# RG-LRU block: per-tile square and sqrt pipeline between ScalarE and VectorE, regrouped activations, and modulation section 9 moved into the last block

A Trainium2 kernel in raw Bass, reviewed for correctness before it was run.

## The reference

~~~python
import jax, jax.numpy as jnp
from jax import lax
import numpy as np
D_MODEL = 1024
BATCH = 1
SEQ = 512
DEPTH = 2
GRID_W = 64
CTX_LEN = 256
N_MIXERS = 2
GLA_HEADS = 4
GLA_DK = D_MODEL // 2
GLA_DV = D_MODEL
GLA_HEAD_K = GLA_DK // GLA_HEADS
GLA_HEAD_V = GLA_DV // GLA_HEADS
GLA_GATE_RANK = 16
GLA_TAU = 16.0
GLA_CHUNK = 64
LRU_WIDTH = D_MODEL
LRU_BLOCKS = 4
LRU_BLOCK = LRU_WIDTH // LRU_BLOCKS
LRU_C = 8.0
CONV_W = 4
CONV_LEFT = 2
FFN_HIDDEN = -(-8 * D_MODEL // (3 * 256)) * 256
EPS = 1e-6
kernel_name = "hybrid_gla_rglru_prefix_dit"
def rmsnorm(x, g):
    xf = x.astype(jnp.float32)
    y = xf * lax.rsqrt(jnp.mean(xf * xf, axis=-1, keepdims=True) + EPS)
    return (y * g.astype(jnp.float32)).astype(x.dtype)
def swiglu(h, w1, w3, w2):
    return (jax.nn.silu(h @ w1) * (h @ w3)) @ w2
def _heads(t, n):
    B, L, F = t.shape
    return t.reshape(B, L, n, F // n).transpose(0, 2, 1, 3)
def _flip_if(t, rev, axis):
    return jnp.flip(t, axis=axis) if rev else t
def gla_chunked(q, k, v, log_a, s0):
    B, H, L, dk = q.shape
    dv = v.shape[-1]
    C = GLA_CHUNK
    N = L // C
    q = q.reshape(B, H, N, C, dk)
    k = k.reshape(B, H, N, C, dk)
    v = v.reshape(B, H, N, C, dv)
    b = jnp.cumsum(log_a.reshape(B, H, N, C, dk), axis=3)
    b_last = b[:, :, :, -1:, :]
    q_dec = q * jnp.exp(b)
    k_inv = k * jnp.exp(-b)
    k_to_end = k * jnp.exp(b_last - b)
    mask = jnp.tril(jnp.ones((C, C), dtype=bool))
    att = jnp.where(mask, jnp.einsum('bhnik,bhnjk->bhnij', q_dec, k_inv), 0.0)
    o_intra = jnp.einsum('bhnij,bhnjv->bhniv', att, v)
    u = jnp.einsum('bhnck,bhncv->bhnkv', k_to_end, v)
    decay = jnp.exp(b_last[:, :, :, 0, :])
    def step(s, inp):
        d, uu = inp
        return d[..., None] * s + uu, s
    s_final, s_prev = lax.scan(step, s0, (jnp.moveaxis(decay, 2, 0), jnp.moveaxis(u, 2, 0)))
    s_prev = jnp.moveaxis(s_prev, 0, 2)
    o_inter = jnp.einsum('bhnck,bhnkv->bhncv', q_dec, s_prev)
    return (o_intra + o_inter).reshape(B, H, L, dv), s_final
def gla_mixer(h_c, h_l, w_in, gw1, gw2, gb, hn_g, w_out, need_ctx):
    f32 = jnp.float32
    B = h_l.shape[0]
    def project(h):
        z = h @ w_in
        q, k, v, g = jnp.split(z, [GLA_DK, 2 * GLA_DK, 2 * GLA_DK + GLA_DV], axis=-1)
        q = _heads(q, GLA_HEADS).astype(f32) * (GLA_HEAD_K ** -0.5)
        return q, _heads(k, GLA_HEADS).astype(f32), _heads(v, GLA_HEADS).astype(f32), g
    def log_gate(h, d):
        z = (h @ gw1[d]) @ gw2[d] + gb[d]
        return _heads(jax.nn.log_sigmoid(z.astype(f32)) / GLA_TAU, GLA_HEADS)
    qc, kc, vc, gc = project(h_c)
    ql, kl, vl, gl = project(h_l)
    s0 = jnp.zeros((B, GLA_HEADS, GLA_HEAD_K, GLA_HEAD_V), f32)
    outs_c, outs_l = [], []
    for d in range(2):
        rev = d == 1
        oc, s_ctx = gla_chunked(_flip_if(qc, rev, 2), _flip_if(kc, rev, 2), _flip_if(vc, rev, 2),
                                _flip_if(log_gate(h_c, d), rev, 2), s0)
        ol, _ = gla_chunked(_flip_if(ql, rev, 2), _flip_if(kl, rev, 2), _flip_if(vl, rev, 2),
                            _flip_if(log_gate(h_l, d), rev, 2), s_ctx)
        outs_c.append(_flip_if(oc, rev, 2))
        outs_l.append(_flip_if(ol, rev, 2))
    def finish(o, g, h):
        Bh, H, L, dv = o.shape
        o = rmsnorm(o, hn_g).transpose(0, 2, 1, 3).reshape(Bh, L, H * dv)
        return ((o * jax.nn.silu(g.astype(f32))) @ w_out).astype(h.dtype)
    y_l = finish(outs_l[0] + outs_l[1], gl, h_l)
    y_c = finish(outs_c[0] + outs_c[1], gc, h_c) if need_ctx else None
    return y_c, y_l
def conv_centred(u, w, b):
    L = u.shape[1]
    up = jnp.pad(u, ((0, 0), (CONV_LEFT, CONV_W - 1 - CONV_LEFT), (0, 0)))
    y = b
    for j in range(CONV_W):
        y = y + up[:, j:j + L, :] * w[j]
    return y
def rglru_coeffs(u, wa, ba, wx, bx, lam):
    B, L, W = u.shape
    ub = u.reshape(B, L, LRU_BLOCKS, LRU_BLOCK)
    r = jax.nn.sigmoid(jnp.einsum('blgi,gij->blgj', ub, wa).reshape(B, L, W) + ba)
    i = jax.nn.sigmoid(jnp.einsum('blgi,gij->blgj', ub, wx).reshape(B, L, W) + bx)
    log_a = -LRU_C * r * jax.nn.softplus(-lam.astype(jnp.float32))
    a = jnp.exp(log_a)
    return a, jnp.sqrt(-jnp.expm1(2.0 * log_a)) * (i * u)
def linear_scan(a, b, h0):
    b = b.at[:, 0].add(a[:, 0] * h0)
    def comb(left, right):
        a1, b1 = left
        a2, b2 = right
        return a1 * a2, a2 * b1 + b2
    _, h = lax.associative_scan(comb, (a, b), axis=1)
    return h
def rglru_mixer(h_c, h_l, w_in, conv_w, conv_b, ga_w, ga_b, gx_w, gx_b, lam, w_out, need_ctx):
    f32 = jnp.float32
    B = h_l.shape[0]
    def branches(h):
        z = h @ w_in
        y, u = jnp.split(z, 2, axis=-1)
        return jax.nn.gelu(y.astype(f32)), conv_centred(u, conv_w, conv_b).astype(f32)
    yc, uc = branches(h_c)
    yl, ul = branches(h_l)
    h0 = jnp.zeros((B, LRU_WIDTH), f32)
    hs_c, hs_l = [], []
    for d in range(2):
        rev = d == 1
        a, b = rglru_coeffs(_flip_if(uc, rev, 1), ga_w[d], ga_b[d], gx_w[d], gx_b[d], lam[d])
        hc = linear_scan(a, b, h0)
        a, b = rglru_coeffs(_flip_if(ul, rev, 1), ga_w[d], ga_b[d], gx_w[d], gx_b[d], lam[d])
        hl = linear_scan(a, b, hc[:, -1])
        hs_c.append(_flip_if(hc, rev, 1))
        hs_l.append(_flip_if(hl, rev, 1))
    y_l = (((hs_l[0] + hs_l[1]) * yl) @ w_out).astype(h_l.dtype)
    y_c = (((hs_c[0] + hs_c[1]) * yc) @ w_out).astype(h_c.dtype) if need_ctx else None
    return y_c, y_l
def setup_inputs(seed: int = 0) -> dict:
    key = jax.random.key(seed)
    ks = list(jax.random.split(key, 32))
    n_gla = (DEPTH + 1) // 2
    n_lru = DEPTH // 2
    D = D_MODEL
    nrm = lambda k, shape, s: jax.random.normal(k, shape, jnp.float32) * s
    u_a = jax.random.uniform(ks[21], (n_lru, 2, LRU_WIDTH), jnp.float32, 0.9, 0.999)
    s_root = u_a ** (1.0 / LRU_C)
    return {
        'x': nrm(ks[0], (BATCH, SEQ, D), 1.0),
        'c': nrm(ks[1], (BATCH, D), 1.0),
        'ctx': nrm(ks[2], (BATCH, CTX_LEN, D), 1.0),
        'c_ctx': nrm(ks[3], (D,), 1.0),
        'norm_mix_g': 1.0 + nrm(ks[4], (DEPTH, D), 0.1),
        'norm_ffn_g': 1.0 + nrm(ks[5], (DEPTH, D), 0.1),
        'w_mod': nrm(ks[6], (DEPTH, D, 6 * D), D ** -0.5),
        'b_mod': nrm(ks[7], (DEPTH, 6 * D), 0.02),
        'gla_w_in': nrm(ks[8], (n_gla, D, 2 * GLA_DK + 2 * GLA_DV), D ** -0.5),
        'gla_gate_w1': nrm(ks[9], (n_gla, 2, D, GLA_GATE_RANK), D ** -0.5),
        'gla_gate_w2': nrm(ks[10], (n_gla, 2, GLA_GATE_RANK, GLA_DK), GLA_GATE_RANK ** -0.5),
        'gla_gate_b': nrm(ks[11], (n_gla, 2, GLA_DK), 0.5),
        'gla_head_norm_g': 1.0 + nrm(ks[12], (n_gla, GLA_HEAD_V), 0.1),
        'gla_w_out': nrm(ks[13], (n_gla, GLA_DV, D), GLA_DV ** -0.5),
        'lru_w_in': nrm(ks[14], (n_lru, D, 2 * LRU_WIDTH), D ** -0.5),
        'lru_conv_w': nrm(ks[15], (n_lru, CONV_W, LRU_WIDTH), CONV_W ** -0.5),
        'lru_conv_b': nrm(ks[16], (n_lru, LRU_WIDTH), 0.02),
        'lru_gate_a_w': nrm(ks[17], (n_lru, 2, LRU_BLOCKS, LRU_BLOCK, LRU_BLOCK), LRU_BLOCK ** -0.5),
        'lru_gate_a_b': nrm(ks[18], (n_lru, 2, LRU_WIDTH), 0.1),
        'lru_gate_x_w': nrm(ks[19], (n_lru, 2, LRU_BLOCKS, LRU_BLOCK, LRU_BLOCK), LRU_BLOCK ** -0.5),
        'lru_gate_x_b': nrm(ks[20], (n_lru, 2, LRU_WIDTH), 0.1),
        'lru_lambda': jnp.log(s_root) - jnp.log1p(-s_root),
        'lru_w_out': nrm(ks[22], (n_lru, LRU_WIDTH, D), LRU_WIDTH ** -0.5),
        'ffn_w1': nrm(ks[23], (DEPTH, D, FFN_HIDDEN), D ** -0.5),
        'ffn_w3': nrm(ks[24], (DEPTH, D, FFN_HIDDEN), D ** -0.5),
        'ffn_w2': nrm(ks[25], (DEPTH, FFN_HIDDEN, D), FFN_HIDDEN ** -0.5),
        'final_norm_g': 1.0 + nrm(ks[26], (D,), 0.1),
    }
def reference(x, c, ctx, c_ctx, norm_mix_g, norm_ffn_g, w_mod, b_mod,
              gla_w_in, gla_gate_w1, gla_gate_w2, gla_gate_b, gla_head_norm_g, gla_w_out,
              lru_w_in, lru_conv_w, lru_conv_b, lru_gate_a_w, lru_gate_a_b, lru_gate_x_w,
              lru_gate_x_b, lru_lambda, lru_w_out, ffn_w1, ffn_w3, ffn_w2, final_norm_g):
    B, S, D = x.shape
    rows = S // GRID_W
    def to_col(t):
        return t.reshape(B, rows, GRID_W, D).transpose(0, 2, 1, 3).reshape(B, S, D)
    def from_col(t):
        return t.reshape(B, GRID_W, rows, D).transpose(0, 2, 1, 3).reshape(B, S, D)
    h_ctx = ctx
    for i in range(DEPTH):
        last = i == DEPTH - 1
        j = i // N_MIXERS
        m_l = (jax.nn.silu(c) @ w_mod[i] + b_mod[i])[:, None, :]
        m_c = (jax.nn.silu(c_ctx) @ w_mod[i] + b_mod[i])[None, None, :]
        sh1, sc1, g1, sh2, sc2, g2 = jnp.split(m_l, 6, axis=-1)
        csh1, csc1, cg1, csh2, csc2, cg2 = jnp.split(m_c, 6, axis=-1)
        a_l = rmsnorm(x, norm_mix_g[i]) * (1.0 + sc1) + sh1
        a_c = rmsnorm(h_ctx, norm_mix_g[i]) * (1.0 + csc1) + csh1
        if i % N_MIXERS == 0:
            y_c, y_l = gla_mixer(a_c, a_l, gla_w_in[j], gla_gate_w1[j], gla_gate_w2[j], gla_gate_b[j],
                                 gla_head_norm_g[j], gla_w_out[j], not last)
        else:
            y_c, y_lc = rglru_mixer(a_c, to_col(a_l), lru_w_in[j], lru_conv_w[j], lru_conv_b[j],
                                    lru_gate_a_w[j], lru_gate_a_b[j], lru_gate_x_w[j], lru_gate_x_b[j],
                                    lru_lambda[j], lru_w_out[j], not last)
            y_l = from_col(y_lc)
        x = x + g1 * y_l
        f_l = rmsnorm(x, norm_ffn_g[i]) * (1.0 + sc2) + sh2
        x = x + g2 * swiglu(f_l, ffn_w1[i], ffn_w3[i], ffn_w2[i])
        if not last:
            h_ctx = h_ctx + cg1 * y_c
            f_c = rmsnorm(h_ctx, norm_ffn_g[i]) * (1.0 + csc2) + csh2
            h_ctx = h_ctx + cg2 * swiglu(f_c, ffn_w1[i], ffn_w3[i], ffn_w2[i])
    return rmsnorm(x, final_norm_g)
_drawn_inputs = setup_inputs
def setup_inputs(seed=0):
    import zlib
    import numpy as np
    out = dict(_drawn_inputs(seed))
    spreads = {}
    factors = {'lru_gate_a_b': 4.921}
    for name, (base, spread) in spreads.items():
        noise = np.random.default_rng([zlib.crc32(name.encode()), seed]).standard_normal(out[name].shape)
        drawn = base * np.exp(spread * noise) if base else spread * noise
        out[name] = __import__('jax').numpy.asarray(drawn.astype(out[name].dtype))
    for name, factor in factors.items():
        out[name] = (out[name] * factor).astype(out[name].dtype)
    return out
~~~

## The kernel before

This version passed the check below.

Parts that the change does not touch are left out, as marked.

~~~python
from contextlib import ExitStack, contextmanager
import concourse.bass as bass
from concourse import mybir
P = 128
F32 = mybir.dt.float32
F32R = mybir.dt.float32r
BF16 = mybir.dt.bfloat16
I32 = mybir.dt.int32
ALU = mybir.AluOpType
ACT = mybir.ActivationFunctionType
LAT, CTX = 512, 256
TOK = LAT + CTX
D = 1024
KT = D // P
HEADS = 4
CHUNK = 64
NCH = TOK // CHUNK
TT = TOK // P
TAU = 16.0
RANK = 16
EPS = 1e-6
GRID_W = 64
ROWS = LAT // GRID_W
FFN = 2816
FT = FFN // P
FFN_PARTS = [(0, 8), (8, 8), (16, 6)]
CONV_W = 4
LRU_C = 8.0
DK_SCALE = float(P) ** -0.5
BOTH = [(0, 0, LAT), (1, LAT, CTX)]
ONLY_LAT = [(0, 0, LAT)]
Q_TURN = 0
Q_STAT = [[4, 58], [0, 0]]
Q_T = 5
Q_HEAD = 6
PER_HEAD = 10
Q_NG = Q_HEAD + HEADS * PER_HEAD
# ... lines 38 to 40 left out
FFN_DUOS = sum(n + 4 for _, n in FFN_PARTS)
Q_STAT[1][0] = Q_FFN0 + FFN_DUOS
Q_LRU = Q_STAT[1][0] + 1
BLOCKS = 4
PER_BLOCK = 6
# ... lines 46 to 48 left out
Q_FINAL = Q_FFN1 + FFN_DUOS
C_GATE1 = 0
C_HEAD = 1
C_G = C_HEAD + 2 * HEADS
C_OUT0 = C_G + 4
C_FFN0 = C_OUT0 + 4
C_LRU = C_FFN0 + FFN_DUOS
C_OUT1 = C_LRU + 4 * BLOCKS
C_FFN1 = C_OUT1 + 4
CHUNKS = C_FFN1 + FFN_DUOS
assert (CHUNKS - 1) % 2 == 0 and (C_OUT1 + 1) % 2 == 0
SEC_FIRST = [1, 0]
SEC_HEAD = 2
V_BMOD, V_NMIX, V_NFFN = 0, 96, 112
V_C, V_GB, V_HN, V_CW, V_CB, V_BA, V_BX, V_LAM, V_END = 0, 16, 24, 26, 58, 66, 82, 98, 114
class Steps:
    def __init__(self, eng, sem):
        self.eng, self.sem, self.base, self.k, self.i, self.per = eng, sem, 0, 0, 0, 0
    def mark(self, ins):
        ins.then_inc(self.sem, 1)
        self.k += 1
    def wait(self):
        self.eng.wait_ge(self.sem, self.base + self.i * self.per + self.k)
    def link(self, ins):
        self.mark(ins)
        self.wait()
    @contextmanager
    def loop(self, n, per):
# ... lines 77 to 82 left out
def build(nc, x, c, ctx_in, c_ctx, norm_mix_g, norm_ffn_g, w_mod, b_mod, gla_w_in, gla_gate_w1, gla_gate_w2,
# ... lines 84 to 86 left out
    with es:
# ... lines 88 to 95 left out
        KB = 1024
        X_AT, A_AT, H_AT = region(24 * KB), region(48 * KB), region(48 * KB)
        W_AT, M_AT, T_AT = region(48 * KB), region(8 * KB), region(24 * KB)
        def small(name, shape, dt=F32):
# ... lines 100 to 102 left out
            return place(name, shape, dt, region(n))
        xres = place("xres", [P, KT, TOK], F32, X_AT)
        a_hi = place("a_hi", [P, KT, TOK], F32R, A_AT)
        a_lo = place("a_lo", [P, KT, TOK], F32R, A_AT + 24 * KB)
# ... lines 107 to 137 left out
        gate = place("gate", [P, 2, TOK], F32, T_AT)
        hid = place("hid", [P, 2, TOK], F32, T_AT + 6 * KB)
        GAP = 2
        UW = LAT + GAP + CTX
        lru_o = place("lru_o", [P, 8, LAT], F32, H_AT)
        lru_y = place("lru_y", [P, 2, LAT], F32, H_AT + 16 * KB)
        gates_r = place("gates_r", [P, 4, 2, TOK], F32, H_AT + 20 * KB)
        U_AT = H_AT + 44 * KB
        u_hi = place("u_hi", [P, 2, TOK], F32R, T_AT)
        u_lo = place("u_lo", [P, 2, TOK], F32R, T_AT + 6 * KB)
        scan_h = [place(f"scan_h{b}", [P, 2, TOK], F32, T_AT + 6 * KB * b) for b in range(2)]
        u_pad = place("u_pad", [P, 2, UW + 4], F32, T_AT + 12 * KB)
        UP_END = T_AT + 12 * KB + 2 * 4 * (UW + 4)
        u_conv = place("u_conv", [P, 2, UW], F32, -(-UP_END // 32) * 32)
        assert UP_END + 32 + 8 * UW <= T_AT + 24 * KB + 1024
        a_squares = xres[:, 0:6, LAT:TOK]
        final_g = place("final_g", [P, D], F32, M_AT)
        y_rows = [place(f"y_rows{b}", [P, D], F32, T_AT + 4 * KB * b) for b in range(4)]
        y_junk = place("y_junk", [P, D], F32, T_AT + 16 * KB)
        region(512)
        ident = small("ident", [P, P])
        ones = small("ones", [P, P])
        mask = small("mask", [P, 2, P])
        resets = small("resets", [P, NCH, CHUNK], BF16)
        vec = small("vec", [P, 2, P])
        cs = small("cs", [P, KT, 2])
        mod = small("mod", [P, 2 * 6, KT, 2])
        gain = small("gain", [P, 4, KT, 2])
        decay = small("decay", [P, 2, NCH])
        lru_c = small("lru_c", [P, 2, 16])
        lw = small("lw", [P, 4, 16])
# ... lines 169 to 171 left out
        duo_psum = [es.enter_context(nc.psum_tensor(f"duo{b}", [P, 3, 512], F32)) for b in range(2)]
        vec_psum = es.enter_context(nc.psum_tensor("vec_psum", [P, 512], F32))
        mod_psum = es.enter_context(nc.psum_tensor("mod_psum", [P, 512], F32))
        def sem(name):
            return es.enter_context(nc.semaphore(name))
# ... lines 177 to 195 left out
        early_hi, early_split = sem("early_hi"), sem("early_split")
        conv_done, u_ready, sig_done, tanh_done, a_sq, factor, root, scanned, lruc_ready = (
            sem("conv_done"), sem("u_ready"), sem("sig_done"), sem("tanh_done"), sem("a_sq"), sem("factor"),
            sem("root"), sem("scanned"), sem("lruc_ready"))
        u_rounded = sem("u_rounded")
# ... lines 201 to 228 left out
        A_READY = {key: KT * n - (6 if n > 4 else 0) for key, n in A_ORDER.items()}
        block = es.enter_context(nc.Block())
        @block.sync
        def _(sp):
# ... lines 233 to 244 left out
            def mod_pieces(u, layer, col, pieces=range(8)):
                v = w_mod[layer].rearrange("(k p) n -> p k n", p=P)
                for p in pieces:
                    sp.wait_ge(mod_used, whole(u) + p + 1)
                    sp.dma_start(mod_ring[p % 2][:], v[:, :, bass.ds(col + p * P, P)]).then_inc(mod_loaded[p % 2], 16)
            def mod_section(s, pieces=range(8)):
                mod_pieces(8 * (s - SEC_HEAD), s // 6, (s % 6) * D, pieces)
            def rows(dst, src):
# ... lines 253 to 266 left out
            def first_section(b):
                sec = SEC_FIRST[b]
                for k in range(0, KT, 2):
                    sp.dma_start(mod_first[b][:, k:k + 2], w_mod[0].rearrange("(k p) n -> p k n", p=P)[
                        :, k:k + 2, sec * D:(sec + 1) * D]).then_inc(first_loaded[b][k // 2], 16)
            first_section(0)
            sp.dma_start(x_rows[:, 0:4], x[0].rearrange("(t p) n -> p t n", p=P)).then_inc(x_loaded, 16)
# ... lines 274 to 298 left out
            gate_columns(1)
            mod_section(5)
            mod_section(6, (0, 1))
            gate_columns(2)
            mod_section(6, (2, 3))
            gate_columns(3)
            mod_section(6, (4, 5))
            columns(C_OUT0, gla_w_out[0], 0)
            mod_section(6, (6, 7))
            for n in range(1, 4):
                columns(C_OUT0 + n, gla_w_out[0], 256 * n)
            def ffn_loads(layer, section):
                ch = C_FFN0 if layer == 0 else C_FFN1
                for part, (first, n) in enumerate(FFN_PARTS):
                    begin = 0
                    if part == 0:
                        columns(ch, ffn_w1[layer], first * P)
                        columns(ch + 1, ffn_w3[layer], first * P)
                        mod_section(section)
                        begin = 1
                    with sp.Fori(begin, n // 2) as i:
# ... lines 320 to 327 left out
            ffn_loads(0, 7)
            ga = lru_gate_a_w[0].rearrange("d g (k p) j -> d g p k j", p=P)
            gx = lru_gate_x_w[0].rearrange("d g (k p) j -> d g p k j", p=P)
            columns(C_LRU, lru_w_in[0], D)
            for n in range(BLOCKS):
                ch = C_LRU + 1 + 4 * n
                columns(ch, lru_w_in[0], 256 * n)
                if n == 0:
                    mod_section(8)
                if n < BLOCKS - 1:
                    ch += 1
                    columns(ch, lru_w_in[0], D + 256 * (n + 1))
                for d in range(2):
                    r = raw[par(ch + 1 + d)]
                    load(ch + 1 + d, (r[:, 0:2], ga[d, n]), (r[:, 2:4], gx[d, n]))
            columns(C_OUT1, lru_w_out[0], 0)
            columns(C_OUT1 + 1, lru_w_out[0], 256)
            mod_section(9)
            mod_section(10)
            for n in range(2, 4):
                columns(C_OUT1 + n, lru_w_out[0], 256 * n)
            ffn_loads(1, 11)
            sp.wait_ge(mod_used, 2 + 8 * 10)
            sp.dma_start(final_g[:], final_norm_g.partition_broadcast(P)).then_inc(final_g_loaded, 16)
            y_dram = out[0].rearrange("(t p) n -> t p n", p=P)
            for t in range(4):
                wait_moved(sp, Q_FINAL + t)
                sp.dma_start(y_dram[t], y_rows[t][:]).then_inc(stored, 16)
            sp.wait_ge(stored, 64)
        @block.gpsimd
        def _(pool):
            pool.memset(raw[0][:, :, 0:P], 0.0).then_inc(pads_made, 1)
            pool.memset(ident[:], 0.0)
# ... lines 361 to 386 left out
            for m in range(6):
                if m % 2 == 0:
                    pool.wait_ge(scanned, m // 2 + 2)
                pool.tensor_copy(a_hi[:, m, 0:LAT], lru_o[:, m]).then_inc(early_hi, 1)
                pool.wait_ge(early_hi, m + 1)
                pool.tensor_tensor(a_lo[:, m, 0:LAT], lru_o[:, m], a_hi[:, m, 0:LAT].bitcast(F32),
                                   ALU.subtract).then_inc(early_split, 1)
            with pool.Fori(0, (CHUNKS - C_OUT1 - 2) // 2) as i:
# ... lines 395 to 397 left out
        def _(pe):
# ... lines 399 to 433 left out
            def split_wait(layer):
                def wait(k):
                    if layer == 0:
                        pe.wait_ge(a_ready, A_READY[("out", 0)] + k + 1)
                    elif k < 6:
                        pe.wait_ge(early_split, k + 1)
                    else:
                        pe.wait_ge(a_ready, A_READY[("out", 1)] + k - 5)
                return wait
            def mod_piece(s, p):
                u = plus(p, 8 * (s - SEC_HEAD)) if not isinstance(s, tuple) else (8 * (s[0] - SEC_HEAD) + p, 8, s[2])
# ... lines 445 to 453 left out
                mm.then_inc(mod_used, 1)
            def turn(s, h):
                reg = isinstance(h, tuple)
                pe.wait_ge(mod_rowed, 2 * whole(s) + (h[2] if reg else h) + 1)
# ... lines 458 to 506 left out
            with pe.Fori(0, HEADS) as h:
# ... lines 508 to 548 left out
                mod_piece(sec, 2)
                mod_piece(sec, 3)
                pe.wait_ge(mod_ready, whole(sec))
                wait_moved(pe, qt)
                wait_moved(pe, qv)
                for g, (d, chunks) in enumerate(STATE_GROUPS):
# ... lines 555 to 562 left out
                    if g == 1:
                        wait_moved(pe, plus(q0, 5))
                        turn(sec, 0)
                    if g >= 1:
                        mod_piece(sec, 3 + g)
                mod_piece(sec, 7)
                for g in range(4):
                    wait_moved(pe, plus(q0, 5 + g)) if g >= 2 else None
# ... lines 571 to 585 left out
                                    mm = pe.matmul(duo(par(qo))[:, tau // 2, c0 + CHUNK * (n % 2):c0 + CHUNK * (n % 2) + CHUNK],
                                                   states[:, s, v * P:(v + 1) * P],
                                                   q_dec[:, d, n * CHUNK:(n + 1) * CHUNK], start=False,
                                                   stop=n % 2 == 1 and d == 1, skip_group_check=True)
                mm.then_inc(duo_done, 1)
                turn(sec, 1)
            with pe.Fori(0, 2) as i:
                for b in range(2):
                    rms_sum((Q_NG + 2 * b, 4, i), BOTH, o_sum[b], o_summed, 2 * i + b + 1)
                    tile_pair((C_G + b, 2, i), (Q_NG + 2 * b + 1, 4, i), BOTH, a_hi, a_lo,
                              pieces=lambda p: mod_piece(6, (2 * b + p, 4, i))).then_inc(duo_done, 1)
                turn(6, (0, 1, i))
            def project_out(layer, parts):
                c0, q0 = (C_OUT0, Q_OUT0) if layer == 0 else (C_OUT1, Q_OUT1)
                if layer == 1:
                    for sec in (9, 10):
                        for h in range(2):
                            mod_pair(sec, h)
                            turn(sec, h)
                with pe.Fori(0, 2) as i:
                    for b in range(2):
                        tile_pair((c0 + b, 2, i), (q0 + b, 2, i), parts, a_hi, a_lo,
                                  ready=split_wait(layer) if b == 0 else None).then_inc(duo_done, 1)
            def ffn(layer, parts):
                ch, q = (C_FFN0, Q_FFN0) if layer == 0 else (C_FFN1, Q_FFN1)
                mod_pair(7 if layer == 0 else 11, 0)
                rms_sum(Q_STAT[layer][1], parts, sqsum, summed, SUMMED[2 * layer + 1])
                turn(7 if layer == 0 else 11, 0)
                mod_pair(7 if layer == 0 else 11, 1)
                turn(7 if layer == 0 else 11, 1)
                hb = 0 if layer == 0 else FT // 2
                for part, (first, n) in enumerate(FFN_PARTS):
                    with pe.Fori(0, n // 2) as i:
                        tile_pair((ch, 2, i), (q, 2, i), parts, a_hi, a_lo,
# ... lines 620 to 627 left out
                    ch, q = ch + 4, q + 4
            def mod_pair(s, half_):
                for p in range(4 * half_, 4 * half_ + 4):
                    mod_piece(s, p)
            project_out(0, BOTH)
            ffn(0, BOTH)
            mod_pair(8, 0)
            rms_sum(Q_STAT[1][0], BOTH, sqsum, summed, SUMMED[2])
            turn(8, 0)
            mod_pair(8, 1)
            turn(8, 1)
            tile_pair(C_LRU, Q_LRU, BOTH, a_hi, a_lo, ready=a_wait(("prep", 1, 0))).then_inc(duo_done, 1)
            def lru_block(n, ch, q, last):
                tile_pair(ch, q, ONLY_LAT, a_hi, a_lo).then_inc(duo_done, 1)
                if not last:
                    ch, q = plus(ch, 1), plus(q, 1)
                    tile_pair(ch, q, BOTH, a_hi, a_lo).then_inc(duo_done, 1)
                pe.wait_ge(u_ready, n + 1)
                for gi in range(4):
                    tile_pair(plus(ch, 1 + gi // 2), plus(q, 1 + gi), BOTH, u_hi, u_lo, rows=2, k0=2 * (gi % 2)
                              ).then_inc(duo_done, 1)
            with pe.Fori(0, BLOCKS - 1) as n:
                lru_block(n, (C_LRU + 1, 4, n), (Q_LRU + 1, PER_BLOCK, n), False)
            lru_block(BLOCKS - 1, C_OUT1 - 3, Q_OUT1 - 5, True)
            project_out(1, ONLY_LAT)
            ffn(1, ONLY_LAT)
            wait_moved(pe, Q_FINAL - 2)
            wait_moved(pe, Q_FINAL - 1)
            for t in range(4):
                q = Q_FINAL + t
                duo_wait(q)
                for f in range(KT):
                    mm = pe.transpose(duo(q)[:, f // 4, (f % 4) * P:(f % 4 + 1) * P], xres[:, f, t * P:(t + 1) * P],
                                      ident[:])
                mm.then_inc(duo_done, 1)
        @block.scalar
        def _(act):
            steps = Steps(act, act_step)
            def high(ch, q_before, cols=256, rows=8):
                if not isinstance(ch, tuple) and ch >= CHUNKS:
                    return
# ... lines 669 to 676 left out
            def tile_psum(q, t, part):
                ps = duo(par(q))
                return ps[:, t, :] if part == 0 else ps[:, 2, t * CTX:(t + 1) * CTX]
            def square(pair, n, width):
                if not isinstance(pair, tuple) and pair >= 2 or isinstance(pair, tuple) and pair[0] >= 2:
                    act.wait_ge(summed, whole(pair) - 1)
                act.activation(sq[par(pair)][:, :, 0:width], xres[:, bass.ds(2 * whole(n), 2), 0:width], ACT.Square
                               ).then_inc(squared, 1)
            def prep(layer, which, parts):
# ... lines 686 to 688 left out
                for part, s, w in parts:
                    ins = act.activation(rinv[:, s:s + w], tile_psum(q, 0, part), ACT.Sqrt, bias=eps[:, 0:1],
                                         scale=1.0 / D)
                    if part == parts[-1][0]:
                        moved(ins, q)
                sec = 6 * layer + 3 * which
                if n == 0:
                    first_copy(1)
                    act.wait_ge(mod_ready, 2)
                for m in range(KT):
# ... lines 699 to 706 left out
                    if n > 0 and m == 0:
                        row_copy([0, 7, 8, 11][n], 1)
            def row_copy(s, h):
                h = h[2] if isinstance(h, tuple) else h
                act.wait_ge(mod_used, 8 * whole(s) + 4 * h - 10)
# ... lines 712 to 783 left out
            def head_square(h):
                if h:
                    act.wait_ge(o_summed, h)
                act.activation(o_sq[:], o_all[:, 2 * h:2 * h + 2], ACT.Square).then_inc(o_squared, 1)
            def output_gate(h):
                q = Q_NG + 2 * h + 1
# ... lines 790 to 811 left out
            def split_out(layer, parts):
# ... lines 813 to 823 left out
                residual_loop(c0, q0, PAIRS[2 * layer + 1], width)
            def residual_loop(c0, q0, pair, width, last=False):
                with act.Fori(0, 2) as i:
                    for b in range(2):
                        if not last:
                            high((c0 + 2 + b, 2, i), (q0 + b, 2, i))
                        wait_moved(act, (q0 + b, 2, i))
                        if pair is not None:
                            square((pair + b, 2, i), (b, 2, i), width)
            def ffn(layer, parts):
                ch, q = (C_FFN0, Q_FFN0) if layer == 0 else (C_FFN1, Q_FFN1)
                for part, (first, n) in enumerate(FFN_PARTS):
                    with act.Fori(0, n // 2) as i:
                        wait_done(act, (q, 2, i))
                        act.wait_ge(duo_moved[(q + 1) % 2], half((q + 1, 2, i)))
                        for k, s, w in parts:
                            ins = act.activation(gate[:, :, s:s + w], part_psum(q, k), ACT.Silu)
                            if k == parts[-1][0]:
                                moved(ins, q)
                        high((ch + 2, 2, i), (q, 2, i))
                        high((ch + 3, 2, i), (q + 1, 2, i))
                    ch, q = ch + n, q + n
                    last = layer == 1 and part == len(FFN_PARTS) - 1
                    if last:
                        for b in range(2):
                            high(ch + 2 + b, q + b)
                    elif part == len(FFN_PARTS) - 1:
                        residual_loop(ch, q, PAIRS[2], TOK)
                    else:
                        with act.Fori(0, 2) as i:
                            for b in range(2):
                                high((ch + 2 + b, 2, i), (q + b, 2, i))
                    ch, q = ch + 4, q + 4
            split_out(0, BOTH)
            row_copy(7, 0)
            prep(0, 1, BOTH)
            ffn(0, BOTH)
            row_copy(8, 0)
            prep(1, 0, BOTH)
            def block_input(q):
                wait_done(act, q)
                steps.mark(act.activation(u_pad[:, :, 2:2 + LAT], part_psum(q, 0), ACT.Copy))
                moved(act.activation(u_pad[:, :, 2 + LAT + GAP:2 + UW], part_psum(q, 1), ACT.Copy), q)
            def lru_block(n, ch, q, last):
                cg = plus(ch, 1 if last else 2)
                qg = plus(q, 1 if last else 2)
                if not last:
                    high(cg, q, rows=4)
                act.wait_ge(conv_done, n + 1)
                act.wait_ge(scanned, n + 1)
                steps.mark(act.activation(u_hi[:, :, 0:LAT], u_conv[:, :, 0:LAT], ACT.Copy))
                act.activation(u_hi[:, :, LAT:TOK], u_conv[:, :, LAT + GAP:UW], ACT.Copy).then_inc(u_rounded, 1)
                wait_done(act, q)
                moved(act.activation(lru_y[:], part_psum(q, 0), ACT.Gelu_apprx_tanh), q)
                if last:
                    high(cg + 1, q, rows=4)
                else:
                    high(plus(cg, 1), plus(q, 1), rows=4)
                    block_input(plus(q, 1))
                for d in range(2):
                    for g in range(2):
                        qd = plus(qg, 2 * d + g)
                        col = (V_BX if g else V_BA) + 8 * d
                        wait_done(act, qd)
                        for t in range(2):
                            for part, s, w in BOTH:
                                ins = act.activation(gates_r[:, 2 * d + g, t, s:s + w], tile_psum(qd, t, part),
                                                     ACT.Sigmoid, bias=vec[:, 1, bass.ds(col + 2 * n + t, 1)])
                                if t == 1 and part == 1:
                                    moved(ins, qd)
                                else:
                                    steps.mark(ins)
                    wait_moved(act, plus(qg, 2 * d))
                    if d == 0:
                        wait_done(act, plus(qg, 3))
                    for t in range(2):
                        steps.mark(act.activation(scan_h[d][:, t], gates_r[:, 2 * d, t], ACT.Tanh,
                                                  scale=lru_c[:, 0, bass.ds(8 * d + 2 * n + t, 1)]))
                    high(plus(cg, 2 + d), plus(qg, 1 + 2 * d))
                steps.wait()
                for d in range(2):
                    for t in range(2):
                        steps.mark(act.activation(gates_r[:, 2 * d, t], gates_r[:, 2 * d, t], ACT.Exp,
                                                  scale=lru_c[:, 1, bass.ds(8 * d + 2 * n + t, 1)]))
                steps.wait()
                if last:
                    row_copy(9, 0)
                for d in range(2):
                    act.wait_ge(factor, 3 * n + 1 + d)
                    act.activation(a_squares, gates_r[:, 2 * d].rearrange("p t (j n) -> p (t j) n", n=CTX), ACT.Square
                                   ).then_inc(a_sq, 1)
                for d in range(2):
                    act.wait_ge(factor, 3 * n + 2 + d)
                    act.activation(scan_h[d][:], scan_h[d][:], ACT.Sqrt).then_inc(root, 1)
            act.wait_ge(lruc_ready, 1)
            block_input(Q_LRU)
            high(C_LRU + 2, Q_LRU)
            with steps.loop(BLOCKS - 1, 22) as n:
                lru_block(n, (C_LRU + 1, 4, n), (Q_LRU + 1, PER_BLOCK, n), False)
            lru_block(BLOCKS - 1, C_OUT1 - 3, Q_OUT1 - 5, True)
            row_copy(9, 1)
            for half_ in range(2):
                row_copy(10, half_)
            split_out(1, ONLY_LAT)
            row_copy(11, 0)
            prep(1, 1, ONLY_LAT)
            ffn(1, ONLY_LAT)
            for t in range(4):
                q = Q_FINAL + t
                wait_done(act, q)
                steps.link(act.activation(y_junk[:], duo(q)[:, 0:2, :].rearrange("p b n -> p (b n)"), ACT.Square,
                                          accum_out=ysum[:, 0, t:t + 1]))
                act.activation(ysum[:, 1, t:t + 1], ysum[:, 0, t:t + 1], ACT.Sqrt, bias=eps[:, 0:1], scale=1.0 / D
                               ).then_inc(y_rooted, 1)
        @block.vector
        def _(dve):
# ... lines 940 to 943 left out
            def tile_psum(q, t, part):
                ps = duo(par(q))
                return ps[:, t, :] if part == 0 else ps[:, 2, t * CTX:(t + 1) * CTX]
            def section(s, row):
                dve.wait_ge(mod_turned, 2 * whole(s) + 2 if s != 9 else 22)
                r = whole(row)
                ps, c0 = (mod_psum, 0) if s in (0, 1) else (vec_psum, turn_column(s))
                dve.tensor_tensor(mod[:, bass.ds(r, 1)].rearrange("p o m v -> p (o m) v"),
                                  ps[:, c0:c0 + 16].rearrange("p (m v) -> p m v", v=2),
                                  vec[:, 0, bass.ds(V_BMOD + 8 * r, 8)].unsqueeze(2).broadcast_to([P, 8, 2]),
                                  ALU.add).then_inc(mod_ready, 1)
            def add_squares(pair, n, width):
                dve.wait_ge(squared, whole(pair) + 1)
                for t in range(2):
                    ins = dve.tensor_tensor(sqsum[:, 0:width], sqsum[:, 0:width], sq[par(pair)][:, t, 0:width], ALU.add)
                    if t == 0:
                        steps.link(ins)
                ins.then_inc(summed, 1)
                dve.wait_ge(summed, whole(pair) + 1)
            def clear_sum():
                steps.link(dve.memset(sqsum[:], 0.0))
            def prep(layer, which, parts):
                n = 2 * layer + which
                width = parts[-1][1] + parts[-1][2]
                g = vec[:, 0, (V_NMIX if which == 0 else V_NFFN) + 8 * layer:][:, 0:8]
                sec = 6 * layer + 3 * which
                dve.wait_ge(mod_ready, [1, 6, 8, 11][n])
                steps.link(dve.scalar_tensor_tensor(out=gain[:, n], in0=mod[:, sec + 1], scalar=1.0,
# ... lines 972 to 1005 left out
            dve.wait_ge(vec_ready, 1)
            steps.wait()
            lam = vec[:, 1, V_LAM:V_LAM + 16]
            steps.link(dve.tensor_scalar(lw[:, 1], lam, -1.0, 0.0, ALU.mult, ALU.max))
            steps.link(dve.tensor_scalar(lw[:, 2], lam, 0.0, None, ALU.max))
            dve.tensor_tensor(lw[:, 3], lw[:, 1], lw[:, 2], ALU.add).then_inc(l_w, 1)
            section(0, SEC_FIRST[0])
            dve.memset(gate2[:], 0.0).then_inc(gate2_zeroed, 1)
# ... lines 1014 to 1096 left out
            def head_sum(h):
                dve.wait_ge(o_squared, h + 1)
                dve.tensor_tensor(o_sum[h % 2][:], o_sq[:, 0], o_sq[:, 1], ALU.add).then_inc(o_summed, 1)
            def split_low(layer, m, width):
                src = o_all if layer == 0 else lru_o
# ... lines 1102 to 1110 left out
            for h in range(HEADS):
# ... lines 1112 to 1116 left out
                for t in range(2):
                    o = o_all[:, 2 * h + t]
                    steps.mark(dve.scalar_tensor_tensor(out=o, in0=o, scalar=vec[:, 1, V_HN + t:V_HN + t + 1],
                                                        in1=o_rinv[:, h], op0=ALU.mult, op1=ALU.mult))
                steps.wait()
                if h < HEADS - 1:
                    apply_gate(h)
# ... lines 1124 to 1159 left out
            def ffn(layer, parts):
                q = Q_FFN0 if layer == 0 else Q_FFN1
                width = parts[-1][1] + parts[-1][2]
                for part, (first, n) in enumerate(FFN_PARTS):
                    with steps.loop(n // 2, 2 if len(parts) == 2 else 1) as i:
# ... lines 1165 to 1173 left out
                        hh = h_hi[:, bass.ds(2 * i, 2), 0:width]
                        steps.link(dve.tensor_copy(hh, hid[:, :, 0:width]))
                        dve.tensor_tensor(h_lo[:, bass.ds(2 * i, 2), 0:width], hid[:, :, 0:width], hh.bitcast(F32),
                                          ALU.subtract).then_inc(hid_ready, 1)
                        dve.wait_ge(hid_ready, HID[layer][part] + i + 1)
# ... lines 1179 to 1192 left out
            def conv(n, q):
                wait_moved(dve, q)
                for j in range(CONV_W):
                    for t in range(2):
                        col = vec[:, 1, bass.ds(V_CW + 8 * j + 2 * n + t, 1)]
                        if j == 0:
                            ins = dve.tensor_scalar(u_conv[:, t], u_pad[:, t, 0:UW], col,
                                                    vec[:, 1, bass.ds(V_CB + 2 * n + t, 1)], ALU.mult, ALU.add)
                        else:
                            ins = dve.scalar_tensor_tensor(out=u_conv[:, t], in0=u_pad[:, t, j:j + UW], scalar=col,
                                                           in1=u_conv[:, t], op0=ALU.mult, op1=ALU.add)
                        if j == CONV_W - 1 and t == 1:
                            ins.then_inc(conv_done, 1)
                        else:
                            steps.mark(ins)
                    if j < CONV_W - 1:
                        steps.wait()
            def lru_block(n, q, last):
                qg = plus(q, 1 if last else 2)
                dve.wait_ge(u_rounded, n + 1)
                steps.mark(dve.tensor_tensor(u_lo[:, :, 0:LAT], u_conv[:, :, 0:LAT], u_hi[:, :, 0:LAT].bitcast(F32),
                                             ALU.subtract))
                dve.tensor_tensor(u_lo[:, :, LAT:TOK], u_conv[:, :, LAT + GAP:UW], u_hi[:, :, LAT:TOK].bitcast(F32),
                                  ALU.subtract).then_inc(u_ready, 1)
                for d in range(2):
                    wait_moved(dve, plus(qg, 1 + 2 * d))
                    g = gates_r[:, 2 * d + 1]
                    steps.mark(dve.tensor_tensor(g[:, :, 0:LAT], g[:, :, 0:LAT], u_conv[:, :, 0:LAT], ALU.mult))
                    ins = dve.tensor_tensor(g[:, :, LAT:TOK], g[:, :, LAT:TOK], u_conv[:, :, LAT + GAP:UW], ALU.mult)
                    if d == 0:
                        steps.mark(ins)
                ins.then_inc(factor, 1)
                if not last:
                    dve.wait_ge(factor, 3 * n + 1)
                    conv(n + 1, plus(q, 1))
                for d in range(2):
                    dve.wait_ge(a_sq, 2 * n + d + 1)
                    h = scan_h[d][:].rearrange("p t (j n) -> p (t j) n", n=CTX)
                    dve.scalar_tensor_tensor(out=h, in0=a_squares, scalar=1.0, in1=h, op0=ALU.add,
                                             op1=ALU.mult).then_inc(factor, 1)
                dve.wait_ge(factor, 3 * n + 3)
                for d in range(2):
                    dve.wait_ge(root, 2 * n + d + 1)
                    g = gates_r[:, 2 * d + 1]
                    steps.link(dve.tensor_tensor(g, g, scan_h[d][:], ALU.mult))
                    order_ = slice(None, None, -1) if d else slice(None)
                    for t in range(2):
                        a_, b_, o_ = gates_r[:, 2 * d, t], gates_r[:, 2 * d + 1, t], scan_h[d][:, t]
                        cx = [v[:, LAT:TOK][:, order_] for v in (o_, a_, b_)]
                        steps.mark(dve.tensor_tensor_scan(*cx, 0.0, ALU.mult, ALU.add))
                    steps.wait()
                    for t in range(2):
                        a_, b_, o_ = gates_r[:, 2 * d, t], gates_r[:, 2 * d + 1, t], scan_h[d][:, t]
                        lt = [v[:, 0:LAT][:, order_] for v in (o_, a_, b_)]
                        last_ = o_[:, LAT:LAT + 1] if d else o_[:, TOK - 1:TOK]
                        steps.mark(dve.tensor_tensor_scan(*lt, last_, ALU.mult, ALU.add))
                    steps.wait()
                steps.link(dve.tensor_tensor(scan_h[0][:, :, 0:LAT], scan_h[0][:, :, 0:LAT], scan_h[1][:, :, 0:LAT],
                                             ALU.add))
                wait_moved(dve, q)
                dve.tensor_tensor(lru_o[:, bass.ds(2 * n, 2)], scan_h[0][:, :, 0:LAT], lru_y[:], ALU.mult
                                  ).then_inc(scanned, 1)
            conv(0, Q_LRU)
            with steps.loop(BLOCKS - 1, 22) as n:
                lru_block(n, (Q_LRU + 1, PER_BLOCK, n), False)
            lru_block(BLOCKS - 1, Q_OUT1 - 5, True)
            project_out(1, ONLY_LAT)
            prep(1, 1, ONLY_LAT)
            section(11, 11)
            ffn(1, ONLY_LAT)
            dve.wait_ge(final_g_loaded, 16)
            for t in range(4):
                q = Q_FINAL + t
                dve.wait_ge(y_rooted, t + 1)
                steps.link(dve.reciprocal(ysum[:, 2, t:t + 1], ysum[:, 1, t:t + 1]))
                moved(dve.scalar_tensor_tensor(out=y_rows[t][:], in0=duo(q)[:, 0:2, :].rearrange("p b n -> p (b n)"),
                                               scalar=ysum[:, 2, t:t + 1], in1=final_g[:], op0=ALU.mult,
                                               op1=ALU.mult), q)
SCAN = [[8, 9, 10, 11, 0, 1, 2, 3, 4, 5, 6, 7], [11, 10, 9, 8, 7, 6, 5, 4, 3, 2, 1, 0]]
STATE_BASE = [11, 0]
STATE_AFTER = [{n: STATE_BASE[d] + s for s, n in enumerate(SCAN[d][:11])} for d in range(2)]
STATE_BEFORE = [{n: (STATE_BASE[d] + s - 1 if s else None) for s, n in enumerate(SCAN[d])} for d in range(2)]
STATE_GROUPS = [(1, SCAN[1][0:6]), (1, SCAN[1][6:11]), (0, SCAN[0][0:6]), (0, SCAN[0][6:11])]
HID = [[0, 4, 8], [11, 15, 19]]
HI_SPLIT = [0, 16, 24, 34]
PAIRS = [0, 4, 8, 12]
SUMMED = [4, 8, 12, 16]
A_ORDER = {("prep", 0, 0): 0, ("out", 0): 1, ("prep", 0, 1): 2, ("prep", 1, 0): 3, ("out", 1): 4, ("prep", 1, 1): 5}
_INS = ["x", "c", "ctx", "c_ctx", "norm_mix_g", "norm_ffn_g", "w_mod", "b_mod", "gla_w_in", "gla_gate_w1",
# ... lines 1282 to 1284 left out
def kernel(**inputs):
# ... lines 1286 to 1291 left out
    for name in _INS:
        a = _np.ascontiguousarray(inputs[name])
        arrays[f"in_{name}_dram"] = a
        args.append(nc.dram_tensor(f"in_{name}_dram", a.shape, _mybir.dt.from_np(a.dtype), kind="ExternalInput").ap())
    args.append(nc.dram_tensor("out_dram", (1, LAT, D), _mybir.dt.float32, kind="ExternalOutput").ap())
# ... lines 1297 to 1300 left out
~~~

## The change

The change regroups the ScalarE work of each RG-LRU block so that all sigmoids run first, then the tanhs, the exps, four smaller squares and two square roots. The squares now go through two half-size buffers, so VectorE can start on one tile while ScalarE fills the other. The modulation matmuls of section 9 move from the output projection into the last block, where the tensor engine would otherwise wait for `u_ready`; the loads and row copies move with them. The sum of the two scan directions is written into `scan_h[1]` instead of `scan_h[0]`.

~~~diff
--- before.py
+++ after.py
@@ -149,9 +149,9 @@
         u_pad = place("u_pad", [P, 2, UW + 4], F32, T_AT + 12 * KB)
         UP_END = T_AT + 12 * KB + 2 * 4 * (UW + 4)
         u_conv = place("u_conv", [P, 2, UW], F32, -(-UP_END // 32) * 32)
         assert UP_END + 32 + 8 * UW <= T_AT + 24 * KB + 1024
-        a_squares = xres[:, 0:6, LAT:TOK]
+        a_squares = [xres[:, 3 * t:3 * t + 3, LAT:TOK] for t in range(2)]
         final_g = place("final_g", [P, D], F32, M_AT)
         y_rows = [place(f"y_rows{b}", [P, D], F32, T_AT + 4 * KB * b) for b in range(4)]
         y_junk = place("y_junk", [P, D], F32, T_AT + 16 * KB)
         region(512)
@@ -339,11 +339,11 @@
                     columns(ch, lru_w_in[0], D + 256 * (n + 1))
                 for d in range(2):
                     r = raw[par(ch + 1 + d)]
                     load(ch + 1 + d, (r[:, 0:2], ga[d, n]), (r[:, 2:4], gx[d, n]))
+            mod_section(9)
             columns(C_OUT1, lru_w_out[0], 0)
             columns(C_OUT1 + 1, lru_w_out[0], 256)
-            mod_section(9)
             mod_section(10)
             for n in range(2, 4):
                 columns(C_OUT1 + n, lru_w_out[0], 256 * n)
             ffn_loads(1, 11)
@@ -597,12 +597,11 @@
                 turn(6, (0, 1, i))
             def project_out(layer, parts):
                 c0, q0 = (C_OUT0, Q_OUT0) if layer == 0 else (C_OUT1, Q_OUT1)
                 if layer == 1:
-                    for sec in (9, 10):
-                        for h in range(2):
-                            mod_pair(sec, h)
-                            turn(sec, h)
+                    for h in range(2):
+                        mod_pair(10, h)
+                        turn(10, h)
                 with pe.Fori(0, 2) as i:
                     for b in range(2):
                         tile_pair((c0 + b, 2, i), (q0 + b, 2, i), parts, a_hi, a_lo,
                                   ready=split_wait(layer) if b == 0 else None).then_inc(duo_done, 1)
@@ -641,8 +640,12 @@
                 tile_pair(ch, q, ONLY_LAT, a_hi, a_lo).then_inc(duo_done, 1)
                 if not last:
                     ch, q = plus(ch, 1), plus(q, 1)
                     tile_pair(ch, q, BOTH, a_hi, a_lo).then_inc(duo_done, 1)
+                else:
+                    for h in range(2):
+                        mod_pair(9, h)
+                        turn(9, h)
                 pe.wait_ge(u_ready, n + 1)
                 for gi in range(4):
                     tile_pair(plus(ch, 1 + gi // 2), plus(q, 1 + gi), BOTH, u_hi, u_lo, rows=2, k0=2 * (gi % 2)
                               ).then_inc(duo_done, 1)
@@ -868,8 +871,11 @@
                 cg = plus(ch, 1 if last else 2)
                 qg = plus(q, 1 if last else 2)
                 if not last:
                     high(cg, q, rows=4)
+                else:
+                    row_copy(9, 0)
+                    row_copy(9, 1)
                 act.wait_ge(conv_done, n + 1)
                 act.wait_ge(scanned, n + 1)
                 steps.mark(act.activation(u_hi[:, :, 0:LAT], u_conv[:, :, 0:LAT], ACT.Copy))
                 act.activation(u_hi[:, :, LAT:TOK], u_conv[:, :, LAT + GAP:UW], ACT.Copy).then_inc(u_rounded, 1)
@@ -892,30 +898,31 @@
                                 if t == 1 and part == 1:
                                     moved(ins, qd)
                                 else:
                                     steps.mark(ins)
-                    wait_moved(act, plus(qg, 2 * d))
                     if d == 0:
-                        wait_done(act, plus(qg, 3))
+                        high(plus(cg, 2), plus(qg, 1))
+                steps.wait()
+                wait_moved(act, plus(qg, 2))
+                wait_moved(act, plus(qg, 3))
+                for d in range(2):
                     for t in range(2):
                         steps.mark(act.activation(scan_h[d][:, t], gates_r[:, 2 * d, t], ACT.Tanh,
                                                   scale=lru_c[:, 0, bass.ds(8 * d + 2 * n + t, 1)]))
-                    high(plus(cg, 2 + d), plus(qg, 1 + 2 * d))
                 steps.wait()
                 for d in range(2):
                     for t in range(2):
                         steps.mark(act.activation(gates_r[:, 2 * d, t], gates_r[:, 2 * d, t], ACT.Exp,
                                                   scale=lru_c[:, 1, bass.ds(8 * d + 2 * n + t, 1)]))
                 steps.wait()
-                if last:
-                    row_copy(9, 0)
+                for k in range(4):
+                    act.wait_ge(factor, 5 * n + (1 if k < 2 else k))
+                    act.activation(a_squares[k % 2], gates_r[:, 2 * (k // 2), k % 2].rearrange("p (j n) -> p j n", n=CTX),
+                                   ACT.Square).then_inc(a_sq, 1)
                 for d in range(2):
-                    act.wait_ge(factor, 3 * n + 1 + d)
-                    act.activation(a_squares, gates_r[:, 2 * d].rearrange("p t (j n) -> p (t j) n", n=CTX), ACT.Square
-                                   ).then_inc(a_sq, 1)
-                for d in range(2):
-                    act.wait_ge(factor, 3 * n + 2 + d)
+                    act.wait_ge(factor, 5 * n + 3 + 2 * d)
                     act.activation(scan_h[d][:], scan_h[d][:], ACT.Sqrt).then_inc(root, 1)
+                high(plus(cg, 3), plus(qg, 3))
             act.wait_ge(lruc_ready, 1)
             block_input(Q_LRU)
             high(C_LRU + 2, Q_LRU)
             with steps.loop(BLOCKS - 1, 22) as n:
@@ -1222,16 +1229,16 @@
                     if d == 0:
                         steps.mark(ins)
                 ins.then_inc(factor, 1)
                 if not last:
-                    dve.wait_ge(factor, 3 * n + 1)
+                    dve.wait_ge(factor, 5 * n + 1)
                     conv(n + 1, plus(q, 1))
-                for d in range(2):
-                    dve.wait_ge(a_sq, 2 * n + d + 1)
-                    h = scan_h[d][:].rearrange("p t (j n) -> p (t j) n", n=CTX)
-                    dve.scalar_tensor_tensor(out=h, in0=a_squares, scalar=1.0, in1=h, op0=ALU.add,
+                for k in range(4):
+                    dve.wait_ge(a_sq, 4 * n + k + 1)
+                    h = scan_h[k // 2][:, k % 2].rearrange("p (j n) -> p j n", n=CTX)
+                    dve.scalar_tensor_tensor(out=h, in0=a_squares[k % 2], scalar=1.0, in1=h, op0=ALU.add,
                                              op1=ALU.mult).then_inc(factor, 1)
-                dve.wait_ge(factor, 3 * n + 3)
+                dve.wait_ge(factor, 5 * n + 5)
                 for d in range(2):
                     dve.wait_ge(root, 2 * n + d + 1)
                     g = gates_r[:, 2 * d + 1]
                     steps.link(dve.tensor_tensor(g, g, scan_h[d][:], ALU.mult))
@@ -1246,12 +1253,12 @@
                         lt = [v[:, 0:LAT][:, order_] for v in (o_, a_, b_)]
                         last_ = o_[:, LAT:LAT + 1] if d else o_[:, TOK - 1:TOK]
                         steps.mark(dve.tensor_tensor_scan(*lt, last_, ALU.mult, ALU.add))
                     steps.wait()
-                steps.link(dve.tensor_tensor(scan_h[0][:, :, 0:LAT], scan_h[0][:, :, 0:LAT], scan_h[1][:, :, 0:LAT],
+                steps.link(dve.tensor_tensor(scan_h[1][:, :, 0:LAT], scan_h[0][:, :, 0:LAT], scan_h[1][:, :, 0:LAT],
                                              ALU.add))
                 wait_moved(dve, q)
-                dve.tensor_tensor(lru_o[:, bass.ds(2 * n, 2)], scan_h[0][:, :, 0:LAT], lru_y[:], ALU.mult
+                dve.tensor_tensor(lru_o[:, bass.ds(2 * n, 2)], scan_h[1][:, :, 0:LAT], lru_y[:], ALU.mult
                                   ).then_inc(scanned, 1)
             conv(0, Q_LRU)
             with steps.loop(BLOCKS - 1, 22) as n:
                 lru_block(n, (Q_LRU + 1, PER_BLOCK, n), False)
~~~

## The check

The check is the build for the chip, then a run in the instruction-level simulator with its race detector on. The run must end, and the outputs must be finite and agree with the reference within bounds. The ways it can end:

A. it passes
B. a data race: two accesses to the same memory (SBUF, PSUM or DRAM) that nothing orders, a PSUM bank conflict among them
C. a semaphore race: a wait that different increments can meet, or an increment or clear that is not ordered with a wait and can change what the wait sees
D. deadlock or hang: instructions wait on each other for ever, whether the build finds the cycle, the simulator stops, or the run times out
E. NaN or inf turns up in an output or on the way
F. wrong values: finite, but they differ from the reference by more than the check allows
G. a read of memory that was never written or still holds another tile's data, or an access out of bounds
H. the build refuses the kernel: no space, an operand or instruction that the hardware rules do not allow, or a check of the builder such as low-precision accumulation
I. the chip stops the program with an error

## The review, before the run

**Step counts.** ScalarE marks per looped trip: 1 (`u_hi`) + 1 (`block_input`) + 12 sigmoids + 4 tanh + 4 exp = 22. VectorE: 1 + 3 + 7 (conv) + 10 + 1 = 22. Both match `steps.loop(BLOCKS - 1, 22)`.

**`factor` and `a_sq`.** VectorE now makes 5 `factor` increments per block (1 product, 4 updates).
- Squares k=0,1 wait for 5n+1. k=2 waits for 5n+2, which is the k=0 update that frees `a_squares[0]`. k=3 waits for 5n+3, which frees `a_squares[1]`.
- The next block's 5n+6 covers every earlier read.
- Sqrt waits for 5n+3 and 5n+5, after both tiles of its direction. `a_sq` waits are 4n+k+1. All are safe.
- Shapes are [P,3,256] on both sides.

**Aliases.** `scan_h[0]` and `scan_h[1]` lie on `u_hi` and `u_lo`. Tanh now runs after the sigmoid loop has done `wait_done` on `qg+3`, so the tensor engine has finished with both. `steps.wait()` and `wait_moved(act, plus(qg, 2))` order the sigmoid results before Tanh. The sum in `scan_h[1]` is read before `scanned`. The next `u_lo` write comes after `u_rounded`, which itself waited on `scanned`.

**Weight chunks.** The `high` order is still cg, cg+1, cg+2, cg+3. Delaying cg+3 to the block's end makes no cycle, because that end does not depend on the next block's matmuls. With `mod_section(9)` ahead of `columns(C_OUT1, ...)`, SP needs `mod_piece(9, 5)`. The tensor engine reaches it before waiting on `u_ready`, and ScalarE serves the turns at the start of its last block. No deadlock.

**Modulation rows: the least trusted place.** `turn(s, h)` waits for `mod_rowed >= 2*s + h + 1`, which relies on exactly one row copy per half. The new `else` branch of ScalarE's `lru_block` performs `row_copy(9, 0)` and `row_copy(9, 1)`. The diff removes the old `row_copy(9, 0)` under `if last:`. It leaves the old call after the last block:

`lru_block(BLOCKS - 1, C_OUT1 - 3, Q_OUT1 - 5, True)` / `row_copy(9, 1)` / `for half_ in range(2): row_copy(10, half_)`

The hunk offsets (+7 on both sides of that place) confirm that nothing was deleted there. Section 9's second half is therefore copied twice.

Taking one `mod_rowed` increment per copy, as the turns require, the count runs:
- (9,0) gives 19 and (9,1) gives 20.
- The repeated (9,1) gives 21.
- (10,0) gives 22 and (10,1) gives 23.

`turn(10, 0)` waits for 21, so the repeat releases it instead of section 10's first copy. Section 11 inherits the shift: `turn(11, 0)` needs 23, which `row_copy(10, 1)` now supplies.

The repeat also reads `mod_psum` without protection. It waits only for `mod_used >= 8*9 + 4 - 10 = 66`, met as soon as `mod_pair(9, 1)` ends. After the four gate pairs the tensor engine enters `project_out(1)` and runs `mod_pair(10, 0)`, writing `mod_psum` up to `mod_used` 70. It passed `turn(9, 1)` at 20, and nothing makes it wait for the third copy. ScalarE is meanwhile in tanh, exp, square and sqrt, then `high(plus(cg, 3), plus(qg, 3))`. That last wait reaches only `qg+3`, before `mod_piece(10, 0)`. A tensor-engine write and a ScalarE read of one PSUM bank are unordered.

A second pair follows. Once `turn(10, 0)` passes at 21, the row buffer is read while `row_copy(10, 0)` may rewrite it, and `mod_pair(10, 1)` writes `mod_psum` while that copy reads it. The Trainium skill's PSUM page says that hardware does not arbitrate such same-bank accesses and raises a collision. Without the detector, section 10 could also come out wrong.

Waits are all `>=`, so a surplus increment does not hang. `mod_rowed` comes only from ScalarE in order, so it is not a race between incrementers.

A 3%, B 82%, C 4%, D 2%, E 1%, F 6%, G 1%, H 1%, I 0%.

Forecast: B

## The result

The version failed with a data race.

~~~text
PsumBankConflict: PSUM bank conflict (core 0): Activation READ(mod_psum) and the earlier PE WRITE(mod_psum) both use PSUM bank 7, partitions 0-31, and nothing orders them: the earlier instruction is PE instruction #7096 and engine Activation is only synchronized with PE instructions through #7064. Two engines may not access one 2048-byte PSUM bank within the same 32-partition quadrant at the same time, reads included and whether or not their bytes overlap (here partitions 0-1 on PE and 0-1 on Activation): the bank is one single-ported RAM per partition and the hardware does not arbitrate. On trn2 the NEFF runs to completion and NRT reports TRAINIUM_NC_ERROR_TYPE_PSUM_COLLISION (NRT_EXEC_COMPLETED_WITH_ERR, code 1004), a colliding read can return corrupted data and a colliding Activation or DVE write is mostly dropped; measured for every pairing of a PE write, an Activation read or write and a DVE read or write in one block, clean across quadrants and across banks. Order the two with a semaphore wait, or put them on different banks. (neuron-cc's scheduler fences such pairs, in a pass concourse does not run; Tile serializes the accesses to each PSUM bank.)
Prior Instruction I-4317 :  PE Matmult out=[dt.float32@mod_psum_set+384:[[512, 2], [1, 128]]] in=[dt.float32@mod_ring1_61_set+896:[[1024, 128], [1, 128]], dt.float32@cs_114_set+14:[[16, 128], [1, 2]]] start_tensor_calc=False stop_tensor_calc=True tile_size=(128, 32) tile_position=(0, 0)  update:S[mod_used]++1
Current Instruction I-6192 : ACT Activation wait:S[mod_turned]>=19 out=[dt.float32@sec_rows_62_set:[[512, 2], [1, 512]]] in=[dt.float32@mod_psum_set:[[512, 2], [1, 512]], 0, 1, 0] func=ActivationFunctionType.Copy  update:S[mod_rowed]++1
~~~

## The repair

A later version passed the same check. Against the failing version:

~~~diff
--- before.py
+++ after.py
@@ -922,19 +922,18 @@
                     act.wait_ge(factor, 5 * n + 3 + 2 * d)
                     act.activation(scan_h[d][:], scan_h[d][:], ACT.Sqrt).then_inc(root, 1)
                 high(plus(cg, 3), plus(qg, 3))
             act.wait_ge(lruc_ready, 1)
             block_input(Q_LRU)
             high(C_LRU + 2, Q_LRU)
             with steps.loop(BLOCKS - 1, 22) as n:
                 lru_block(n, (C_LRU + 1, 4, n), (Q_LRU + 1, PER_BLOCK, n), False)
             lru_block(BLOCKS - 1, C_OUT1 - 3, Q_OUT1 - 5, True)
-            row_copy(9, 1)
             for half_ in range(2):
                 row_copy(10, half_)
             split_out(1, ONLY_LAT)
             row_copy(11, 0)
             prep(1, 1, ONLY_LAT)
             ffn(1, ONLY_LAT)
             for t in range(4):
                 q = Q_FINAL + t
                 wait_done(act, q)
~~~

## Why

**The fault.** The change gives ScalarE's last block two new calls, `row_copy(9, 0)` and `row_copy(9, 1)`, in the `else` branch at its start. It deletes the old `row_copy(9, 0)` under `if last:`. The old `row_copy(9, 1)` after `lru_block(BLOCKS - 1, C_OUT1 - 3, Q_OUT1 - 5, True)` stays, so the second half of section 9 is copied twice. The tensor engine produces that half only once, through `mod_pair(9, 1)` in its own new `else` branch.

**Why the repeat is unordered.**
1. `row_copy` waits on `mod_used` for `8 * whole(s) + 4 * h - 10`, which is 72 + 4 - 10 = 66 for (9, 1). SP's last wait on `mod_used`, `2 + 8 * 10`, shows 82 once all sections through 11 are done. So 66 is the count after section 9, and it was reached long before the repeat.
2. The message shows a second wait, `S[mod_turned]>=19`. That is 2·9 + 1, the turn of section 9's first half, and it is also long past.
3. On the tensor engine, `turn(9, 1)` needs `mod_rowed` at 2·9 + 1 + 1 = 20, which the first `row_copy(9, 1)` supplies. The engine then runs the four gate pairs and enters `project_out(1, ONLY_LAT)`, where `mod_pair(10, 0)` writes `mod_psum`. Nothing there waits for another copy of section 9.

**Reading the message.** The write lands at `mod_psum_set+384`, the fourth 128-column piece of a half. Its operands `mod_ring1_61_set+896` and `cs_114_set+14` are the last of eight k steps (7·128 and 7·2). This must be piece 3 of section 10. Piece 7 of that section comes after `turn(10, 0)`, which needs `mod_rowed` at 21, and only the repeat takes it from 20 to 21.

The gap from #7064 to #7096 is 32. That fits four pieces of eight matmuls after the last gate pair, if only matmuls are numbered. What exactly #7064 is stays unsettled, because the lines that would show it are left out.

The reader cannot be the first `row_copy(9, 1)`. The repaired version keeps that call with the same arguments and passes.

**What else was out of order.** The surplus increment shifts `mod_rowed` by one. `turn(10, 0)` at 21 is released by the repeat rather than by `row_copy(10, 0)`. That copy could then overlap the turn's read of the row buffer, and `mod_pair(10, 1)` could overlap that copy's read of `mod_psum`. The run stopped at the first conflict, so these later pairs, and any wrong values from them, are not run.

**The repair.** Its only change deletes the leftover `row_copy(9, 1)`. Each half of sections 9 and 10 then has one copy and one turn. `row_copy(10, 0)` takes `mod_rowed` to 21 after its own wait for `mod_used` at 8·10 - 10 = 70, which means after `mod_pair(10, 0)`.

This cures the fault, since the extra read and the extra increment are both gone. It does not merely silence the check. The split `a_squares`, the new `factor` counts, the sum in `scan_h[1]` and the moved `mod_section(9)` load all remain in the passing version, so without the leftover call they do not cause the failure.

## On a chip

It could fail there too: the Trainium skill's PSUM page reports that a TensorE write and a ScalarE read meeting in one bank and quadrant raise `PSUM_COLLISION` (status 1004), and that such reads mostly return wrong data. Whether the two overlap in time on a given chip run was not run. Even without an overlap, the early release of `turn(10, 0)` could pass on stale rows; this follows from the code's counts.

## The review in hindsight

The review was right in both letter and cause. The deciding step was listing every `row_copy` of section 9 after the change and finding the old call outside the hunks: "The hunk offsets (+7 on both sides of that place) confirm that nothing was deleted there."

From there it computed the stale wait (66) and the tensor engine's position (`mod_used` up to 70, past `turn(9, 1)`). It named the pair the tool reported, a `mod_pair(10, 0)` write against the repeated read. It also saw that waits of the `>=` form would let the surplus increment through without a hang, which kept it from choosing a deadlock.

The reported `mod_turned` wait sits in lines left out of the listing. At 19 it adds no protection, so the argument stands.

## What to carry to other kernels

When a producer and consumer handshake moves to another place in the program, list every call of each side before and after the move, including unchanged lines outside the diff, and match them one to one. A surplus call need not hang when waits are `>=`: here its own waits were already met, so it could read a shared PSUM bank while the next round was being written. Its extra increment can also release later waits on the same semaphore one step early, so recompute the running count past the place of the edit.
